# A change to a kernel

A Trainium2 kernel in Tile. Each change is traced through the code before it is run; then its result is given, and at the end why.

## The inputs

From the reference program:

~~~python
D_MODEL = 1024
BATCH = 1
SEQ = 1024
DEPTH = 2
ATTN_HEADS = 8
ATTN_KV_HEADS = 2
ATTN_HEAD_DIM = D_MODEL // ATTN_HEADS
ATTN_WIDTH = ATTN_HEADS * ATTN_HEAD_DIM
ATTN_KV_WIDTH = ATTN_KV_HEADS * ATTN_HEAD_DIM
ATTN_ROT_DIM = ATTN_HEAD_DIM // 4
IDX_HEADS = 8
IDX_DIM = 64
IDX_ROT_DIM = IDX_DIM // 4
INDEX_TOPK = 256
Q_BLOCK = 128
ROPE_THETA = 500000.0
GDN_HEADS = 8
GDN_DK = 128
GDN_DV = 128
GDN_QK_WIDTH = GDN_HEADS * GDN_DK
GDN_WIDTH = GDN_HEADS * GDN_DV
GDN_QKV_WIDTH = 2 * GDN_QK_WIDTH + GDN_WIDTH
CONV_K = 4
CHUNK = 64
N_BRANCH = 2
NORM_EPS = 1e-6
IN_SPLITS = [
    ATTN_WIDTH,
    ATTN_KV_WIDTH,
    ATTN_KV_WIDTH,
    ATTN_WIDTH,
    IDX_HEADS * IDX_DIM,
    IDX_DIM,
    IDX_HEADS,
    GDN_QKV_WIDTH,
    GDN_WIDTH,
    GDN_HEADS,
    GDN_HEADS,
    N_BRANCH * D_MODEL,
]
IN_COLS = sum(IN_SPLITS)
IN_SPLIT_IDX = [sum(IN_SPLITS[:i + 1]) for i in range(len(IN_SPLITS) - 1)]
kernel_name = "hybrid_dsa_gated_deltanet_parallel"
def setup_inputs(seed: int = 0) -> dict:
    key = jax.random.key(seed)
    ks = jax.random.split(key, 12)
    x = jax.random.normal(ks[0], (BATCH, SEQ, D_MODEL), jnp.float32)
    positions = jnp.broadcast_to(jnp.arange(SEQ, dtype=jnp.int32), (BATCH, SEQ))
    norm_gain = 1.0 + 0.02 * jax.random.normal(ks[1], (DEPTH, D_MODEL), jnp.float32)
    w_in = jax.random.normal(ks[2], (DEPTH, D_MODEL, IN_COLS), jnp.float32) * D_MODEL ** -0.5
    conv_w = jax.random.normal(ks[3], (DEPTH, CONV_K, GDN_QKV_WIDTH), jnp.float32) * CONV_K ** -0.5
    a_log = jnp.log(jax.random.uniform(ks[4], (DEPTH, GDN_HEADS), jnp.float32, 1.0, 16.0))
    dt = jnp.exp(jax.random.uniform(ks[5], (DEPTH, GDN_HEADS), jnp.float32,
                                    math.log(1e-3), math.log(1e-1)))
    dt_bias = dt + jnp.log(-jnp.expm1(-dt))
    gdn_norm_gain = 1.0 + 0.02 * jax.random.normal(ks[6], (DEPTH, GDN_DV), jnp.float32)
    idx_k_gain = 1.0 + 0.02 * jax.random.normal(ks[7], (DEPTH, IDX_DIM), jnp.float32)
    w_out = jax.random.normal(ks[8], (DEPTH, D_MODEL, D_MODEL), jnp.float32) * D_MODEL ** -0.5
    final_gain = 1.0 + 0.02 * jax.random.normal(ks[9], (D_MODEL,), jnp.float32)
    return {"x": x, "positions": positions, "norm_gain": norm_gain, "w_in": w_in,
            "conv_w": conv_w, "a_log": a_log, "dt_bias": dt_bias,
            "gdn_norm_gain": gdn_norm_gain, "idx_k_gain": idx_k_gain,
            "w_out": w_out, "final_gain": final_gain}
def setup_inputs(seed=0):
    import zlib
    import numpy as np
    out = dict(_drawn_inputs(seed))
    spreads = {}
    factors = {'norm_gain': 3.334, 'gdn_norm_gain': 6.059, 'idx_k_gain': 8.0, 'final_gain': 2.848}
    for name, (base, spread) in spreads.items():
        noise = np.random.default_rng([zlib.crc32(name.encode()), seed]).standard_normal(out[name].shape)
        drawn = base * np.exp(spread * noise) if base else spread * noise
        out[name] = __import__('jax').numpy.asarray(drawn.astype(out[name].dtype))
    for name, factor in factors.items():
        out[name] = (out[name] * factor).astype(out[name].dtype)
    return out
~~~

## The kernel

This version passes the check below. Parts that the changes do not touch are left out, as marked.

~~~python
import math
from contextlib import ExitStack
import numpy as np
import concourse.bass as bass
import concourse.tile as tile
from concourse import mybir
from concourse._compat import with_exitstack
import concourse._compat as _compat
def _warn_once_fixed(msg, *args, **kwargs):
    kwargs.pop("level", None)
_compat.warn_once_per_call_stack = _warn_once_fixed
_compat.log.warn_once_per_call_stack = _warn_once_fixed
try:
    bass.log.warn_once_per_call_stack = _warn_once_fixed
except Exception:
    pass
F32 = mybir.dt.float32
F32R = mybir.dt.float32r
F16 = mybir.dt.float16
BF16 = mybir.dt.bfloat16
I32 = mybir.dt.int32
AF = mybir.ActivationFunctionType
OP = mybir.AluOpType
AX = mybir.AxisListType
PSUM = bass.MemoryType.PSUM
DRAM = bass.MemoryType.DRAM
P = 128
S = 1024
D = 1024
T = S // P
KT = D // P
HEADS = 8
KVH = 2
GROUP = HEADS // KVH
IDXH = 8
IDXD = 64
TOPK = 256
EPS = 1e-6
THETA = 500000.0
C_Q, C_K, C_V, C_ZA, C_IDX, C_QKVB, C_ZB, C_BETA, C_GA, C_GB = (
    0, 1024, 1280, 1536, 2560, 3144, 6216, 7240, 7256, 8280)
IDXW = 600
BIG = 3.0e38
MASKED = -1.0e30
SEL = list(range(TOPK // P, T))
SEL_STAGES = [([7], [6]), ([5, 2], [4, 3])]
SEL_ROOM = max(sum((t + 1) * P for t in a + b) for a, b in SEL_STAGES)
def ap(t, offset, dims):
    return bass.AP(tensor=t.tensor, offset=t.offset + offset, ap=dims)
class Trunk:
    def __init__(self, ctx, tc, args):
        self.tc, self.nc = tc, tc.nc
        (self.x, self.positions, self.norm_gain, self.w_in, self.conv_w, self.a_log, self.dt_bias,
         self.gdn_gain, self.idx_gain, self.w_out, self.final_gain, self.out) = args
        self.depth = self.w_in.shape[0]
        self.const = ctx.enter_context(tc.tile_pool(name="const", bufs=1))
        self.dram = ctx.enter_context(tc.tile_pool(name="scratch", bufs=1, space=DRAM))
        self.psum = ctx.enter_context(tc.tile_pool(name="psum", bufs=2, space=PSUM))
        self.act = ctx.enter_context(tc.tile_pool(name="act", bufs=1))
        self.small = ctx.enter_context(tc.tile_pool(name="small", bufs=2))
    def big(self):
        return self.psum.tile([P, 1024], F32, name="big", bufs=2)
    def tr(self):
        return self.psum.tile([P, 512], F32, name="tr", bufs=2)
    def rsqrt(self, v, n):
        nc = self.nc
        y = self.small.tile([P, n], F32, name="rs_y")
        t = self.small.tile([P, n], F32, name="rs_t")
        yi = y.bitcast(I32)
        nc.vector.tensor_scalar(yi, v.bitcast(I32), 1, None, op0=OP.logical_shift_right)
        nc.vector.tensor_scalar(yi, yi, -1.0, float(0x5F3759DF), op0=OP.mult, op1=OP.add)
        for _ in range(3):
            nc.vector.tensor_mul(t, y, y)
            nc.vector.scalar_tensor_tensor(t, t, -0.5, v, op0=OP.mult, op1=OP.mult)
            nc.vector.scalar_tensor_tensor(y, t, 1.5, y, op0=OP.add, op1=OP.mult)
        return y
    def split(self, hi, lo, src):
        self.nc.scalar.copy(hi, src)
        self.nc.vector.tensor_sub(lo, src, hi.bitcast(F32))
    def constants(self):
        nc, c = self.nc, self.const
        self.ident = c.tile([P, P], F32, name="ident")
        nc.gpsimd.memset(self.ident, 0.0)
        nc.gpsimd.affine_select(self.ident, self.ident, pattern=[[-1, P]], compare_op=OP.not_equal, fill=1.0,
                                base=0, channel_multiplier=1)
        self.ones = c.tile([P, 1], F32, name="ones")
        nc.gpsimd.memset(self.ones, 1.0)
        def tri(name, fill_in, fill_out, cm, step, base, dtype=F32):
            m = c.tile([P, P], dtype, name=name)
            nc.gpsimd.memset(m, fill_in)
            nc.gpsimd.affine_select(m, m, pattern=[[step, P]], compare_op=OP.is_ge, fill=fill_out, base=base,
                                    channel_multiplier=cm)
            return m
        self.tri_in = tri("tri_in", 1.0, 0.0, -1, 1, 0)
        self.tri_out = tri("tri_out", 1.0, 0.0, 1, -1, -1)
        self.tri_mid = c.tile([P, P], F32, name="tri_mid")
        nc.vector.tensor_copy(self.tri_mid[64:], self.tri_in[64:])
        nc.vector.tensor_scalar(self.tri_mid[:64], self.tri_out[:64], -1.0, None, op0=OP.mult)
        self.mask_ji = tri("mask_ji", 0.0, MASKED, -1, 1, 0)
        self.causal_sel = tri("causal_sel", BIG, -BIG, 1, -1, 0)
        self.causal01 = c.tile([P, 2 * P], BF16, name="causal01")
        nc.gpsimd.memset(self.causal01, 0.0)
        nc.gpsimd.affine_select(self.causal01[:, P:], self.causal01[:, P:], pattern=[[-1, P]],
                                compare_op=OP.is_ge, fill=MASKED, base=0, channel_multiplier=1)
        self.xinit = c.tile([P, 8, 32], F32, name="xinit")
        nc.gpsimd.memset(self.xinit, 0.0)
        for q in range(4):
            nc.gpsimd.affine_select(self.xinit[32 * q:32 * q + 32], self.xinit[32 * q:32 * q + 32],
                                    pattern=[[1, 8], [-1, 32]], compare_op=OP.not_equal, fill=1.0, base=8 * q,
                                    channel_multiplier=0)
        self.rope_tables()
        self.feat, self.ig, self.nexpa, self.dtb = [], [], [], []
        for l in range(self.depth):
            rows = c.tile([P, P], F32, name=f"rows{l}")
            nc.sync.dma_start(out=rows[0:96], in_=self.conv_w[l].rearrange("j (t c) -> (j t) c", c=P))
            nc.sync.dma_start(out=rows[96:104], in_=self.norm_gain[l].rearrange("(t c) -> t c", c=P))
            nc.sync.dma_start(out=rows[104:105], in_=self.gdn_gain[l][None, :])
            pt = self.tr()
            nc.tensor.transpose(pt[:, :105], rows[:105], self.ident[:105, :105])
            f = c.tile([P, 105], F32, name=f"feat{l}")
            nc.vector.tensor_copy(f, pt[:, :105])
            nc.vector.tensor_scalar(f[:, 104:105], f[:, 104:105], 0.25, None, op0=OP.mult)
            self.feat.append(f)
            g = c.tile([P, IDXD], F32, name=f"ig{l}")
            nc.sync.dma_start(out=g, in_=ap(self.idx_gain[l], 0, [[0, P], [1, IDXD]]))
            self.ig.append(g)
            al = c.tile([P, 8], F32, name=f"al{l}")
            nc.sync.dma_start(out=al, in_=ap(self.a_log[l], 0, [[0, P], [1, 8]]))
            nc.scalar.activation(al, al, AF.Exp)
            nc.vector.tensor_scalar(al, al, -1.0, None, op0=OP.mult)
            self.nexpa.append(al)
            db = c.tile([P, 8], F32, name=f"db{l}")
            nc.sync.dma_start(out=db, in_=ap(self.dt_bias[l], 0, [[0, P], [1, 8]]))
            self.dtb.append(db)
    def rope_tables(self):
        nc, c = self.nc, self.const
        rot_a, rot_i = 32, 16
        freqs = np.concatenate([
            np.float32(THETA) ** (-np.arange(0, r, 2, dtype=np.float32) / np.float32(r)) for r in (rot_a, rot_i)
        ]).astype(np.float32)
        n = len(freqs)
        self.cos = c.tile([P, T, n], F32, name="cos")
        self.sin = c.tile([P, T, n], F32, name="sin")
        with self.tc.tile_pool(name="rope", bufs=1) as w:
            pos_i = w.tile([P, T], I32, name="pos_i")
            nc.sync.dma_start(out=pos_i, in_=self.positions.rearrange("b (t p) -> p (b t)", p=P))
            pos = w.tile([P, T], F32, name="pos")
            nc.vector.tensor_copy(pos, pos_i)
            inv = w.tile([P, n], F32, name="inv")
            for i, f in enumerate(freqs):
                nc.gpsimd.memset(inv[:, i:i + 1], float(f))
            r = w.tile([P, T, n], F32, name="r")
            nc.vector.tensor_mul(r, pos[:, :, None].to_broadcast([P, T, n]), inv[:, None, :].to_broadcast([P, T, n]))
            k = w.tile([P, T, n], F32, name="k")
# ... lines 155 to 162 left out
            t = w.tile([P, T, n], F32, name="t")
# ... lines 164 to 171 left out
    def rope(self, pool, v, tok, which, heads):
        nc = self.nc
        sl, half = which
        nt = tok.stop - tok.start
        shape = [P, nt, heads, half]
        co = self.cos[:, tok, None, sl].to_broadcast(shape)
        si = self.sin[:, tok, None, sl].to_broadcast(shape)
        x1, x2 = v[..., 0:half], v[..., half:2 * half]
        a = pool.tile(shape, F32, name="rope_a", bufs=2)
        b = pool.tile(shape, F32, name="rope_b", bufs=2)
# ... lines 182 to 187 left out
    def norm_stats(self, pool, xs, ssq):
        for t in range(T):
            junk = pool.tile([P, D], F32, name="sq_junk", bufs=2)
            self.nc.scalar.activation(junk, xs[t], AF.Square, accum_out=ssq[:, t:t + 1])
    def make_h(self, l, pool, xs):
        nc = self.nc
        ht = [self.act.tile([P, KT, S], F32R, name=n) for n in ("hi_t", "lo_t")]
        for t in range(T):
            ssq = self.small.tile([P, 1], F32, name="n_ssq")
            junk = pool.tile([P, D], F32, name="sq_junk", bufs=2)
            nc.scalar.activation(junk, xs[t], AF.Square, accum_out=ssq)
            nc.vector.tensor_scalar(ssq, ssq, 1.0 / D, EPS, op0=OP.mult, op1=OP.add)
            rstd = self.rsqrt(ssq, 1)
            hn = pool.tile([P, D], F32, name="hn", bufs=2)
            nc.vector.tensor_scalar(hn, xs[t], rstd, None, op0=OP.mult)
            for half in range(2):
# ... lines 204 to 207 left out
                g = pool.tile([P, 4, P], F32, name="hg", bufs=2)
                gain = self.feat[l][:, 96 + 4 * half:100 + 4 * half, None].to_broadcast([P, 4, P])
                nc.vector.tensor_mul(g, pt.rearrange("p (k t) -> p k t", k=4), gain)
                ks = slice(4 * half, 4 * half + 4)
                ts = slice(t * P, (t + 1) * P)
                self.split(ht[0][:, ks, ts], ht[1][:, ks, ts], g)
        return ht
    def w_tiles(self, pool, srcs, n, bufs):
        nc = self.nc
        raw = pool.tile([P, 512], F32, name="w_raw", bufs=3)
        for o, w, a in srcs:
            dst = raw[:, o:o + w]
            if len(a.shape) == 3:
                dst = dst.rearrange("p (k c) -> p k c", k=a.shape[1])
            nc.sync.dma_start(out=dst, in_=a)
        hi = pool.tile([P, 512], F32R, name="w_hi", bufs=bufs)
        lo = pool.tile([P, 512], F32R, name="w_lo", bufs=bufs)
        self.split(hi[:, :n], lo[:, :n], raw[:, :n])
        return hi, lo
    def proj_tokens(self, pool, w, pieces, act, evac, bufs=10):
        nc = self.nc
# ... lines 229 to 244 left out
    def proj_feat(self, pool, w, c0, act, bufs=4):
# ... lines 246 to 251 left out
        for k in range(KT):
            cs = slice((k % 4) * P, (k % 4 + 1) * P)
            for i, (a, b) in enumerate(((0, 0), (0, 1), (1, 0))):
                for half in range(2):
                    hs = slice(half * 512, half * 512 + 512)
                    nc.tensor.matmul(acc[:, hs], ws[k // 4][a][:, cs], act[b][:, k, hs], start=k == 0 and i == 0,
                                     stop=k == KT - 1 and i == 2)
        return acc
    def token_phase(self, l, ht):
        nc, tc = self.nc, self.tc
        w = self.w_in[l]
        dr = self.dram
        self.qs = dr.tile([S, D], F32, name="qs")
        self.ks = dr.tile([S, 256], F32, name="ks")
        self.vs = dr.tile([S, 256], F32, name="vs")
        self.scs = {t: dr.tile([P, (t + 1) * P], F32, name=f"sc{t}") for t in SEL}
        with tc.tile_pool(name="tok", bufs=1) as p:
            raw = p.tile([P, T, IDXW], F32, name="idx_raw")
            for i in range(2):
                pieces = [(C_IDX, 300)] if i == 0 else [(C_IDX + 300, 284), (C_BETA, 16)]
                self.proj_tokens(p, w, pieces, ht, lambda t, a, i=i: nc.scalar.copy(raw[:, t, 300 * i:300 * i + 300], a))
            self.decays(l, p, raw)
            self.index_scores(l, p, raw)
            def evac(t, a, chunk):
                st = p.tile([P, 512], F32, name="stage", bufs=3)
                nc.scalar.copy(st, a)
                rows = slice(t * P, (t + 1) * P)
                heads = 4 if chunk < 2 else 2
                v = st[:, :heads * P].rearrange("p (o h d) -> p o h d", o=1, d=P)
                self.rope(p, v, slice(t, t + 1), self.rope_a, heads)
                if chunk < 2:
                    nc.sync.dma_start(out=self.qs[rows, chunk * 512:chunk * 512 + 512], in_=st)
                else:
                    nc.sync.dma_start(out=self.ks[rows], in_=st[:, :256])
                    nc.sync.dma_start(out=self.vs[rows], in_=st[:, 256:])
            for ch in range(3):
                self.proj_tokens(p, w, [(512 * ch, 512)], ht, lambda t, a, ch=ch: evac(t, a, ch))
    def decays(self, l, p, raw):
        nc = self.nc
        sm = self.small
        shape = [P, T, 8]
        mk = lambda n: sm.tile(shape, F32, name=n, bufs=1)
        self.beta = mk("beta")
        nc.scalar.activation(self.beta, raw[:, :, 584:592], AF.Exp, scale=-1.0)
        nc.vector.tensor_scalar(self.beta, self.beta, 1.0, None, op0=OP.add)
        nc.vector.reciprocal(self.beta, self.beta)
        z, u, w1, d, q = (mk(f"sp_{i}") for i in range(5))
        nc.vector.tensor_add(z, raw[:, :, 592:600], self.dtb[l][:, None, :].to_broadcast(shape))
        nc.vector.tensor_scalar(u, z, -1.0, None, op0=OP.mult)
# ... lines 301 to 311 left out
        nc.vector.tensor_add(w1, w1, d)
        g = mk("g")
        nc.vector.scalar_tensor_tensor(g, z, 0.0, w1, op0=OP.max, op1=OP.add)
        nc.vector.tensor_mul(g, g, self.nexpa[l][:, None, :].to_broadcast(shape))
        g2 = g.rearrange("p t h -> p (t h)")
        pt = self.tr()
        for i, m in enumerate((self.tri_in, self.tri_out, self.tri_mid)):
            nc.tensor.matmul(pt[:, 64 * i:64 * i + 64], m, g2, start=True, stop=True)
        self.egc, self.egs, self.ngm = mk("egc"), mk("egs"), mk("ngm")
        f = lambda t: t.rearrange("p t h -> p (t h)")
        nc.scalar.activation(f(self.egc), pt[:, 0:64], AF.Exp)
# ... lines 323 to 325 left out
        for i, m in enumerate((self.tri_mid, self.tri_in)):
            pr = self.tr()
            nc.tensor.matmul(pr[:64, :P], g2, m, start=True, stop=True)
            row = sm.tile([64, P], F32, name=f"row{i}", bufs=1)
            nc.vector.tensor_copy(row, pr[:64, :P])
            scr = self.dram.tile([T, 8, P], F32, name=f"rows{i}")
            nc.sync.dma_start(out=scr.rearrange("t h c -> (t h) c"), in_=row)
            self.rows.append(scr)
    def index_scores(self, l, p, raw):
        nc = self.nc
        shape = [P, T, 8]
        wi = self.small.tile(shape, F32, name="w_idx", bufs=1)
        nc.vector.tensor_scalar(wi, raw[:, :, 576:584], IDXH ** -0.5 * IDXD ** -0.5, None, op0=OP.mult)
        kd = p.tile([P, T, 2, IDXD], F32, name="kd")
        kn = kd[:, :, 0, :]
        sq = p.tile([P, T, IDXD], F32, name="k_sq")
        kr = raw[:, :, 512:576]
        nc.vector.tensor_mul(sq, kr, kr)
        ssq = self.small.tile([P, T], F32, name="k_ssq")
        nc.vector.tensor_reduce(ssq, sq, axis=AX.X, op=OP.add)
        nc.vector.tensor_scalar(ssq, ssq, 1.0 / IDXD, EPS, op0=OP.mult, op1=OP.add)
        r = self.rsqrt(ssq, T)
        kshape = [P, T, IDXD]
        nc.vector.tensor_mul(kn, kr, r[:, :, None].to_broadcast(kshape))
# ... lines 350 to 352 left out
        kh = p.tile([P, S], F32R, name="k_hi")
        kl = p.tile([P, S], F32R, name="k_lo")
# ... lines 355 to 363 left out
        for t in SEL:
            qd = p.tile([P, IDXH, 2, IDXD], F32, name="qd", bufs=2)
            src = raw[:, t, 0:512].rearrange("p (h d) -> p h d", d=IDXD)
            nc.gpsimd.tensor_copy(qd[:, :, 0, :], src)
            nc.gpsimd.tensor_copy(qd[:, :, 1, :], src)
            qi = p.tile([P, IDXH, P], F32R, name="qi", bufs=2)
            for half in range(2):
                pt = self.tr()
                for i in range(4):
                    nc.tensor.transpose(pt[:, i * P:(i + 1) * P], qd[:, 4 * half + i].rearrange("p a d -> p (a d)"),
                                        self.ident)
                dst = qi[:, 4 * half:4 * half + 4, :].rearrange("p h t -> p (h t)")
# ... lines 376 to 378 left out
            sc = p.tile([P, S], F32, name="sc", bufs=2)
            for h in range(IDXH):
# ... lines 381 to 385 left out
                rel = p.tile([P, S], F32, name="relu", bufs=2)
# ... lines 387 to 394 left out
    def select(self, p):
        self.masks = {t: self.dram.tile([P, (t + 1) * P], BF16, name=f"mask{t}") for t in SEL}
        for on_dve, on_act in SEL_STAGES:
            yield from self.select_stage(p, on_dve + on_act, len(on_dve))
    def select_stage(self, p, blocks, n_dve):
        nc = self.nc
        nb = len(blocks)
        room = p.tile([P, SEL_ROOM], F32, name="scores", bufs=1)
# ... lines 403 to 408 left out
        mk = lambda n, dt=F32: self.small.tile([P, 4], dt, name=n, bufs=1)[:, :nb]
        cnt, sgn, tau, dec = mk("t_cnt"), mk("t_sgn"), mk("t_tau"), mk("t_dec", I32)
        bits, cand, neg, ncand = mk("t_bits", I32), mk("t_cand", I32), mk("t_neg", I32), mk("t_ncand", I32)
        f = lambda a, i: a[:, i:i + 1].bitcast(F32)
        def count(i, thr, op):
            junk = p.tile([P, S], F16, name="t_junk", bufs=1)
            nc.vector.tensor_scalar(junk[:, :sc[i].shape[1]], sc[i], thr, 0.0, op0=op, op1=OP.add,
                                    accum_out=cnt[:, i:i + 1])
# ... lines 417 to 424 left out
        for b in range(30, -1, -1):
            nc.vector.tensor_scalar(cand, bits, 1 << b, None, op0=OP.bitwise_or)
            nc.vector.tensor_scalar(ncand[:, n_dve:], cand[:, n_dve:], -2 ** 31, None, op0=OP.bitwise_xor)
            for i in range(n_dve, nb):
                n = sc[i].shape[1]
                junk = p.tile([P, S], F16, name="t_junk2", bufs=1)
# ... lines 431 to 440 left out
            yield
        lo, far = mk("t_lo", I32), mk("t_far", I32)
        nc.vector.tensor_scalar(lo, bits, 0xFFFF, None, op0=OP.bitwise_and)
        nc.vector.tensor_scalar(lo, lo, 1.0, None, op0=OP.add)
        nc.vector.tensor_scalar(far, bits, 0x7FFF0000, None, op0=OP.bitwise_and)
        nc.vector.tensor_scalar(cand, lo, 0x10000, None, op0=OP.bitwise_and)
        nc.vector.tensor_tensor(far, far, cand, op=OP.add)
        nc.vector.tensor_scalar(lo, lo, 0xFFFF, None, op0=OP.bitwise_and)
        nc.vector.tensor_tensor(far, far, lo, op=OP.bitwise_or)
        nc.vector.tensor_scalar(lo, neg, 31, None, op0=OP.logical_shift_left)
        nc.vector.tensor_tensor(far, far, lo, op=OP.bitwise_or)
        up, step = mk("t_up", I32), mk("t_step", I32)
        nc.vector.tensor_tensor(step, far, bits, op=OP.bitwise_xor)
        nc.vector.tensor_scalar(lo, neg, -1.0, None, op0=OP.mult)
        nc.vector.tensor_tensor(lo, lo, step, op=OP.bitwise_and)
        nc.vector.tensor_tensor(bits, bits, lo, op=OP.bitwise_xor)
        nc.vector.tensor_tensor(up, bits, step, op=OP.bitwise_xor)
        yield
        for i in range(nb):
            count(i, f(up, i), OP.is_ge)
        nc.vector.tensor_scalar(dec, cnt, float(TOPK), None, op0=OP.is_ge)
        nc.vector.tensor_scalar(dec, dec, -1.0, None, op0=OP.mult)
        nc.vector.tensor_tensor(dec, dec, step, op=OP.bitwise_and)
        nc.vector.tensor_tensor(bits, bits, dec, op=OP.bitwise_xor)
        yield
        for i in range(nb):
            count(i, f(bits, i), OP.is_gt)
        rest = mk("t_rest")
        nc.vector.tensor_scalar(rest, cnt, -1.0, float(TOPK), op0=OP.mult, op1=OP.add)
        yield
        for i, t in enumerate(blocks):
            n = (t + 1) * P
            thr = f(bits, i)
            eq = p.tile([P, S], F16, name="t_junk", bufs=1)
            run = p.tile([P, S], F16, name="t_run", bufs=1)
            nc.vector.tensor_scalar(eq[:, :n], sc[i], thr, None, op0=OP.is_equal)
            nc.vector.tensor_tensor_scan(run[:, :n], eq[:, :n], eq[:, :n], 0.0, op0=OP.add, op1=OP.bypass)
            nc.vector.scalar_tensor_tensor(eq[:, :n], run[:, :n], rest[:, i:i + 1], eq[:, :n], op0=OP.is_gt,
                                           op1=OP.mult)
            nc.vector.scalar_tensor_tensor(run[:, :n], sc[i], thr, eq[:, :n], op0=OP.is_lt, op1=OP.max)
            msk = p.tile([P, S], BF16, name="t_junk", bufs=1)
            nc.vector.tensor_scalar(msk[:, :n], run[:, :n], MASKED, None, op0=OP.mult)
            nc.sync.dma_start(out=self.masks[t], in_=msk[:, :n])
            yield
    def gated(self, l, wp, p, ht, cz, cg, name):
        nc = self.nc
        w = self.w_in[l]
        z = self.proj_feat(wp, w, cz, ht)
        th = p.tile([P, S], F32, name="th", bufs=1)
        nc.scalar.activation(th, z, AF.Tanh, scale=0.5)
        b = p.tile([P, S], F32, name=name, bufs=1)
        nc.vector.scalar_tensor_tensor(b, th, 1.0, z, op0=OP.add, op1=OP.mult)
        g = self.proj_feat(wp, w, cg, ht)
        th = p.tile([P, S], F32, name="th", bufs=1)
        nc.scalar.activation(th, g, AF.Tanh, scale=0.5)
        nc.vector.scalar_tensor_tensor(b, th, 1.0, b, op0=OP.add, op1=OP.mult)
        return b
    def feature_phase(self, l, ht):
        nc, tc = self.nc, self.tc
        self.ya = self.dram.tile([HEADS, P, S], F32, name="ya_gate")
        self.yb = self.dram.tile([HEADS, P, S], F32, name="yb")
        with tc.tile_pool(name="feat_w", bufs=1) as wp, tc.tile_pool(name="feat", bufs=1) as p:
            xt = []
            for i in range(2):
                a = p.tile([P, T, P], F32, name=f"xt{i}")
                nc.gpsimd.memset(a, 0.0)
                if i == 0:
                    xf = p.tile([P, T, 64], F32, name="xf")
                    nc.gpsimd.memset(xf, 0.0)
                xt.append((a, xf))
            sel = self.select(p)
            def background(n):
                for _ in range(n):
                    next(sel, None)
            for h in range(HEADS):
                self.gdn_head(l, wp, p, ht, h, xt[h % 2], background)
            for _ in sel:
                pass
            for f in range(HEADS):
                b = self.gated(l, wp, p, ht, C_ZA + f * P, C_GA + f * P, "gate")
                nc.sync.dma_start(out=self.ya[f], in_=b)
    def gdn_head(self, l, wp, p, ht, h, xt, background):
        nc = self.nc
        w = self.w_in[l]
        feat = self.feat[l]
        XT, XF = xt
        kf = p.tile([P, S], F32, name="kf", bufs=2)
        qf = p.tile([P, S], F32, name="qf", bufs=1)
        vv = p.tile([P, S], F32, name="vv", bufs=1)
        for base, dst in ((1024, kf), (0, qf), (2048, vv)):
            ct = (base + h * P) // P
            cw = lambda j: feat[:, 24 * j + ct:24 * j + ct + 1]
            ps = self.proj_feat(wp, w, C_QKVB + base + h * P, ht)
            xp = p.tile([P, S + 4], F32, name="xp", bufs=1)
            nc.gpsimd.memset(xp[:, 0:4], 0.0)
            nc.scalar.copy(xp[:, 4:], ps)
            nc.scalar.activation(dst, ps, AF.Copy, scale=cw(3))
            for j in range(3):
                nc.vector.scalar_tensor_tensor(dst, xp[:, 1 + j:1 + j + S], cw(j), dst, op0=OP.mult, op1=OP.add)
            th = p.tile([P, S], F32, name="th", bufs=1)
            nc.scalar.activation(th, dst, AF.Tanh, scale=0.5)
            nc.vector.scalar_tensor_tensor(dst, th, 1.0, dst, op0=OP.add, op1=OP.mult)
            background(2)
        pss = self.tr()
        for i, src in enumerate((kf, qf)):
            sq = p.tile([P, S], F32, name="th", bufs=1)
            nc.scalar.activation(sq, src, AF.Square)
            for c in range(T):
                nc.tensor.matmul(pss[:, 8 * i + c:8 * i + c + 1], sq[:, c * P:(c + 1) * P], self.ones, start=True, stop=True)
        sm = self.small
        v16 = sm.tile([P, 16], F32, name="g_v16")
        nc.vector.tensor_scalar(v16, pss[:, :16], 1.0, 4 * EPS, op0=OP.mult, op1=OP.add)
        rr = self.rsqrt(v16, 16)
        rk, rq = rr[:, 0:8], rr[:, 8:16]
        mk = lambda n: sm.tile([P, T], F32, name=n)
        beta, egc, egs, ngm = (a[:, :, h] for a in (self.beta, self.egc, self.egs, self.ngm))
        br, nc_, nce, rq2 = mk("g_br"), mk("g_nc"), mk("g_nce"), mk("g_rq2")
        nc.vector.tensor_mul(br, beta, rk)
        nc.vector.scalar_tensor_tensor(nc_, br, -1.0, rk, op0=OP.mult, op1=OP.mult)
        nc.vector.tensor_mul(nce, nc_, egc)
        nc.vector.tensor_scalar(br, br, 0.5, None, op0=OP.mult)
        nc.vector.tensor_scalar(rq, rq, P ** -0.5, None, op0=OP.mult)
        nc.vector.tensor_mul(rq2, rq, rq)
        ptc = self.tr()
        nc.tensor.transpose(ptc[:T, :P], nc_, self.ident)
        crow = sm.tile([T, P], F32, name="g_crow")
        nc.scalar.copy(crow, ptc[:T, :P])
        cscr = self.dram.tile([T * 4, 32], F32, name="cscr", bufs=2)
        nc.sync.dma_start(out=cscr.rearrange("(t b) i -> t (b i)", b=4), in_=crow)
        ccomp = sm.tile([P, 32], F32, name="g_ccomp")
        for q in range(4):
            nc.sync.dma_start(out=ccomp[32 * q:32 * q + 32], in_=cscr)
        E = p.tile([P, T, P], F32, name="wide", bufs=1)
        nc.sync.dma_start(out=E, in_=ap(self.rows[0], h * P, [[0, P], [8 * P, T], [1, P]]))
        nc.vector.tensor_add(E, E, self.mask_ji[:, None, :].to_broadcast([P, T, P]))
        for c in range(T):
            nc.scalar.activation(E[:, c], E[:, c], AF.Exp, bias=ngm[:, c:c + 1])
        qd = p.tile([P, T, P], F32, name="qdec", bufs=2)
        nc.sync.dma_start(out=qd, in_=ap(self.rows[1], h * P, [[0, P], [8 * P, T], [1, P]]))
        nc.scalar.activation(qd, qd, AF.Exp)
        egt = mk("g_egt")
        nc.vector.tensor_copy(egt, qd[:, :, P - 1])
        nc.vector.tensor_mul(qd, qd, qf.rearrange("p (c t) -> p c t", c=T))
        kdec = p.tile([P, T, P], F32, name="kdec", bufs=2)
        vb = p.tile([P, T, P], F32, name="vb", bufs=2)
        for src, dst, col in ((kf, kdec, egs), (vv, vb, br)):
            for half in range(2):
                pt = self.tr()
                for i in range(4):
                    c = 4 * half + i
                    nc.tensor.transpose(pt[:, i * P:(i + 1) * P], src[:, c * P:(c + 1) * P], self.ident)
                cs = slice(4 * half, 4 * half + 4)
                nc.vector.tensor_mul(dst[:, cs], pt.rearrange("p (c d) -> p c d", c=4),
                                     col[:, cs, None].to_broadcast([P, 4, P]))
        H = p.tile([P, T, P], F32, name="H", bufs=1)
        A = p.tile([P, T, P], F32, name="A", bufs=2)
        for c in range(0, T, 2):
            pg = self.tr()
            for i in range(2):
                cs = slice((c + i) * P, (c + i + 1) * P)
                for j, a in enumerate((kf, qf)):
                    o0 = 256 * i + P * j
                    nc.tensor.matmul(pg[:, o0:o0 + P], kf[:, cs], a[:, cs], start=True, stop=True)
            pg4 = pg.rearrange("p (c a i) -> p c a i", c=2, a=2)
            nc.vector.tensor_mul(H[:, c:c + 2], pg4[:, :, 0], E[:, c:c + 2])
            nc.vector.tensor_mul(A[:, c:c + 2], pg4[:, :, 1], E[:, c:c + 2])
        self.inverse(p, H, nc_, ccomp, XT, XF)
        background(2)
        o = p.tile([P, T, P], F32, name="o", bufs=1)
        osq = sm.tile([P, T], F32, name="g_osq")
        st = None
        for c in range(T):
            cs = slice(c * P, (c + 1) * P)
            if st is None:
                r = vb[:, c]
            else:
                pk = self.psum.tile([P, P], F32, name="ch", bufs=1)
                nc.tensor.matmul(pk, kf[:, cs], st, start=True, stop=True)
                r = p.tile([P, P], F32, name="g_r", bufs=2)
                nc.vector.scalar_tensor_tensor(r, pk, nce[:, c:c + 1], vb[:, c], op0=OP.mult, op1=OP.add)
            pu = self.psum.tile([P, P], F32, name="ch", bufs=1)
            nc.tensor.matmul(pu, XT[:, c], r, start=True, stop=True)
            u = p.tile([P, P], F32, name="g_u", bufs=2)
            nc.vector.tensor_copy(u, pu)
            if c < T - 1:
                pn = self.psum.tile([P, P], F32, name="ch", bufs=1)
                nc.tensor.matmul(pn, kdec[:, c], u, start=True, stop=True)
                new = p.tile([P, P], F32, name="g_s", bufs=2)
                if st is None:
                    nc.vector.tensor_copy(new, pn)
                else:
                    nc.vector.scalar_tensor_tensor(new, st, egt[:, c:c + 1], pn, op0=OP.mult, op1=OP.add)
            po = self.psum.tile([P, P], F32, name="oc", bufs=1)
            if st is not None:
                nc.tensor.matmul(po, qd[:, c], st, start=True, stop=False)
            nc.tensor.matmul(po, A[:, c], u, start=st is None, stop=True)
            junk = p.tile([P, P], F32, name="g_junk", bufs=1)
            nc.scalar.activation(junk, po, AF.Square, accum_out=osq[:, c:c + 1])
            nc.scalar.copy(o[:, c], po)
            st = new
        background(2)
        b = self.gated(l, wp, p, ht, C_ZB + h * P, C_GB + h * P, "gate")
        ms = mk("g_ms")
        nc.vector.tensor_mul(ms, osq, rq2)
        nc.vector.tensor_scalar(ms, ms, 1.0 / P, EPS, op0=OP.mult, op1=OP.add)
        rs = self.rsqrt(ms, T)
        nc.vector.tensor_mul(rs, rs, rq)
        nc.vector.tensor_mul(o, o, rs[:, :, None].to_broadcast([P, T, P]))
        for half in range(2):
            pt = self.tr()
            for i in range(4):
                nc.tensor.transpose(pt[:, i * P:(i + 1) * P], o[:, 4 * half + i], self.ident)
            bs = b[:, half * 512:half * 512 + 512]
            nc.vector.scalar_tensor_tensor(bs, pt, feat[:, 104:105], bs, op0=OP.mult, op1=OP.mult)
        nc.sync.dma_start(out=self.yb[h], in_=b)
    def inverse(self, p, H, nc_, ccomp, XT, XF):
        nc = self.nc
        hs = self.dram.tile([T, 4, 32, 32], F32, name="hscr", bufs=2)
        for b in range(4):
            bs = slice(32 * b, 32 * b + 32)
            nc.sync.dma_start(out=hs[:, b].rearrange("c j i -> j c i"), in_=H[bs, :, bs])
        ln = p.tile([P, 32, 32], F32, name="wide", bufs=1)
        for q in range(4):
            nc.sync.dma_start(out=ln[32 * q:32 * q + 32], in_=hs.rearrange("c b j i -> (c b) j i"))
        nc.vector.tensor_mul(ln, ln, ccomp[:, None, :].to_broadcast([P, 32, 32]))
        nc.vector.memset(ln.rearrange("p j i -> p (j i)")[:, 0:1024:33], 1.0)
        X = p.tile([P, 8, 32], F32, name="xc", bufs=1)
        nc.vector.tensor_copy(X, self.xinit)
        for i in range(1, 32):
            tmp = p.tile([P, 8, 32], F32, name="xtmp", bufs=1)
            nc.vector.tensor_mul(tmp[:, :, :i + 1], X[:, :, :i + 1],
                                 ln[:, None, :i + 1, i].to_broadcast([P, 8, i + 1]))
            nc.vector.tensor_reduce(X[:, :, i], tmp[:, :, :i + 1], axis=AX.X, op=OP.add)
        xs = self.dram.tile([4, T, 4, 8, 32], F32, name="xscr", bufs=2)
        nc.sync.dma_start(out=xs.rearrange("q c b k i -> (q c b) (k i)"), in_=X.rearrange("p k i -> p (k i)"))
        for b in range(4):
            for q in range(4):
                r0 = 32 * b + 8 * q
                nc.sync.dma_start(out=XT[r0:r0 + 8, :, 32 * b:32 * b + 32],
                                  in_=xs[q, :, b].rearrange("c k i -> k c i"))
        for b in range(3):
            bs = slice(32 * b, 32 * b + 32)
            co = 32 if b == 1 else 0
            nc.vector.transpose(XF[bs, :, co:co + 32], XT[bs, :, bs])
        ncb = lambda sl, n: nc_[sl, :, None].to_broadcast([sl.stop - sl.start, T, n])
        y2 = p.tile([P, T, 32], F32, name="y2", bufs=1)
        for b in (0, 2):
            k, m = slice(32 * b, 32 * b + 32), slice(32 * b + 32, 32 * b + 64)
            py = self.tr()
            for c in range(T):
                nc.tensor.matmul(py[m, 32 * c:32 * c + 32], H[k, c, m], XF[k, c, 0:32], start=True, stop=True)
            nc.vector.tensor_mul(y2[m], py[m, :256].rearrange("p (c i) -> p c i", c=T), ncb(m, 32))
        for b in (0, 2):
            k, m = slice(32 * b, 32 * b + 32), slice(32 * b + 32, 32 * b + 64)
            pz = self.tr()
            for c in range(T):
                nc.tensor.matmul(pz[k, 32 * c:32 * c + 32], y2[m, c], XT[m, c, m], start=True, stop=True)
            nc.scalar.copy(XT[k, :, m], pz[k, :256].rearrange("p (c i) -> p c i", c=T))
        m = slice(32, 64)
        pw = self.tr()
        for c in range(T):
            nc.tensor.matmul(pw[m, 32 * c:32 * c + 32], XT[m, c, m], y2[m, c], start=True, stop=True)
        nc.scalar.copy(XF[m, :, 0:32], pw[m, :256].rearrange("p (c i) -> p c i", c=T))
        k, m = slice(0, 64), slice(64, 128)
        py = self.tr()
        for c in range(T):
            nc.tensor.matmul(py[m, 64 * c:64 * c + 64], H[k, c, m], XF[k, c], start=True, stop=True)
        y3 = p.tile([P, T, 64], F32, name="y3", bufs=1)
        nc.vector.tensor_mul(y3[m], py[m].rearrange("p (c i) -> p c i", c=T), ncb(m, 64))
        pz = self.tr()
        for c in range(T):
            nc.tensor.matmul(pz[k, 64 * c:64 * c + 64], y3[m, c], XT[m, c, m], start=True, stop=True)
        nc.scalar.copy(XT[k, :, m], pz[k].rearrange("p (c i) -> p c i", c=T))
    def attention(self, l):
        nc, tc = self.nc, self.tc
        scale = P ** -0.5
        mx = [self.act.tile([P, KT, S], F32R, name=n) for n in ("hi_t", "lo_t")]
        with tc.tile_pool(name="att", bufs=1) as p:
            kt = [p.tile([P, KVH, S], F32R, name=n) for n in ("kt_hi", "kt_lo")]
            vt = [p.tile([P, T, 256], F32R, name=n) for n in ("vt_hi", "vt_lo")]
            with tc.tile_pool(name="att_load", bufs=1) as lp:
                vraw = lp.tile([P, T, 256], F32, name="raw")
                nc.sync.dma_start(out=vraw, in_=self.vs.rearrange("(t p) c -> p t c", p=P))
                self.split(vt[0], vt[1], vraw)
                kraw = lp.tile([P, T, 256], F32, name="raw")
# ... lines 726 to 734 left out
            for t in range(T):
                n = (t + 1) * P
                ts = slice(t * P, (t + 1) * P)
                qraw = p.tile([P, D], F32, name="qraw", bufs=2)
                nc.sync.dma_start(out=qraw, in_=self.qs[ts])
                ga = p.tile([P, HEADS, P], F32, name="ga", bufs=2)
                nc.sync.dma_start(out=ga, in_=self.ya[:, :, ts].rearrange("h p t -> p h t"))
                yb = p.tile([P, HEADS, P], F32, name="yb_t", bufs=2)
                nc.sync.dma_start(out=yb, in_=self.yb[:, :, ts].rearrange("h p t -> p h t"))
                if t in SEL:
                    mask = p.tile([P, S], BF16, name="mask", bufs=2)
# ... lines 746 to 748 left out
                for g in range(KVH):
                    qt = [p.tile([P, GROUP, P], F32R, name=nm, bufs=2) for nm in ("qt_hi", "qt_lo")]
# ... lines 751 to 756 left out
                    pr = p.tile([P, GROUP, S], F32, name="pr", bufs=2)
                    for i in range(GROUP):
# ... lines 759 to 764 left out
                        mval = self.small.tile([P, 1], F32, name="a_max", bufs=4)
                        row = pr[:, i, :n]
                        nc.vector.tensor_tensor_reduce(row, ps[:, :n], mask[:, :n], 1.0, -BIG, OP.add, OP.max, mval)
                        nmax = self.small.tile([P, 1], F32, name="a_nmax", bufs=4)
                        nc.vector.tensor_scalar(nmax, mval, -scale, None, op0=OP.mult)
                        den = self.small.tile([P, 1], F32, name="a_den", bufs=4)
# ... lines 771 to 773 left out
                    po = self.psum.tile([P, 512], F32, name="oc", bufs=1)
                    for j in range(t + 1):
# ... lines 776 to 778 left out
                        pth = p.tile([P, 512], F32R, name="pt_hi", bufs=3)
                        ptl = p.tile([P, 512], F32R, name="pt_lo", bufs=3)
# ... lines 781 to 785 left out
                    mix = p.tile([P, GROUP, P], F32, name="mix", bufs=2)
# ... lines 787 to 789 left out
                    self.split(mx[0][:, hs, ts], mx[1][:, hs, ts], mix)
        return mx
    def run(self):
        nc, tc = self.nc, self.tc
        self.constants()
        xscr = self.dram.tile([S, D], F32, name="xscr_layer")
        src = self.x.rearrange("b s d -> (b s) d")
        with tc.tile_pool(name="first", bufs=1) as p:
            xs = []
            for t in range(T):
                a = p.tile([P, D], F32, name="x", bufs=T)
                nc.sync.dma_start(out=a, in_=src[t * P:(t + 1) * P])
                xs.append(a)
            ht = self.make_h(0, p, xs)
        for l in range(self.depth):
            self.token_phase(l, ht)
            self.feature_phase(l, ht)
            mx = self.attention(l)
            with tc.tile_pool(name="outp", bufs=1) as p:
                xs = []
                for t in range(T):
                    a = p.tile([P, D], F32, name="x", bufs=T)
                    nc.sync.dma_start(out=a, in_=src[t * P:(t + 1) * P])
                    xs.append(a)
                def evac(t, a, ch):
                    s = xs[t][:, ch * 512:ch * 512 + 512]
                    nc.vector.tensor_add(s, s, a)
                for ch in range(2):
                    self.proj_tokens(p, self.w_out[l], [(512 * ch, 512)], mx, lambda t, a, ch=ch: evac(t, a, ch))
                if l + 1 < self.depth:
                    for t in range(T):
                        nc.sync.dma_start(out=xscr[t * P:(t + 1) * P], in_=xs[t])
                    src = xscr
                    ht = self.make_h(l + 1, p, xs)
                else:
                    self.finish(p, xs)
    def finish(self, p, xs):
        nc = self.nc
        out = self.out.rearrange("b s d -> (b s) d")
        fgain = p.tile([P, D], F32, name="fgain")
        nc.sync.dma_start(out=fgain, in_=ap(self.final_gain, 0, [[0, P], [1, D]]))
        for t in range(T):
            ssq = self.small.tile([P, 1], F32, name="n_ssq")
            junk = p.tile([P, D], F32, name="sq_junk", bufs=2)
            nc.scalar.activation(junk, xs[t], AF.Square, accum_out=ssq)
            nc.vector.tensor_scalar(ssq, ssq, 1.0 / D, EPS, op0=OP.mult, op1=OP.add)
            rstd = self.rsqrt(ssq, 1)
            y = p.tile([P, D], F32, name="hn", bufs=2)
            nc.vector.scalar_tensor_tensor(y, xs[t], rstd, fgain, op0=OP.mult, op1=OP.mult)
            nc.sync.dma_start(out=out[t * P:(t + 1) * P], in_=y)
@with_exitstack
def kernel_body(ctx, tc, *args):
    Trunk(ctx, tc, args).run()
_INS = ["x", "positions", "norm_gain", "w_in", "conv_w", "a_log", "dt_bias", "gdn_norm_gain", "idx_k_gain",
        "w_out", "final_gain"]
_OUTS = [((1, S, D), "float32")]
def kernel(**inputs):
# ... lines 847 to 850 left out
    for name in _INS:
        a = np.ascontiguousarray(inputs[name])
        arrays[f"in_{name}_dram"] = a
        args.append(nc.dram_tensor(f"in_{name}_dram", a.shape, mybir.dt.from_np(a.dtype), kind="ExternalInput").ap())
    for i, (shape, dtype) in enumerate(_OUTS):
        args.append(nc.dram_tensor(f"out_{i}_dram", shape, mybir.dt.from_np(np.dtype(dtype)),
# ... lines 857 to 859 left out
    r = _run(nc, [arrays], core_ids=[0])
    return r.results[0]["out_0_dram"]
~~~

## The check

Each version is built for the chip and then run in the instruction-level simulator with its race detector on. The run must end, and the outputs must be finite and agree with the reference within bounds. A version can fail by a data race, a semaphore race, a deadlock, NaN or inf, wrong values, a read of memory that it has not written, or a refusal by the build. The simulator fills memory that was never written with NaN and refuses most reads of bytes that still belong to an earlier tile. Tile gives a tile its slot at its first write; tiles of one tag take their slots in the order in which the code first writes them, while other ready work may be reordered; a deadlock over slots is found when the kernel is built.

## Change 1, to the kernel above

~~~diff
--- before.py
+++ after.py
@@ -62,9 +62,10 @@
         return self.psum.tile([P, 1024], F32, name="big", bufs=2)
     def tr(self):
         return self.psum.tile([P, 512], F32, name="tr", bufs=2)
-    def rsqrt(self, v, n):
-        nc = self.nc
-        y = self.small.tile([P, n], F32, name="rs_y")
+    def rsqrt(self, v, n, y=None):
+        nc = self.nc
+        if y is None:
+            y = self.small.tile([P, n], F32, name="rs_y")
         t = self.small.tile([P, n], F32, name="rs_t")
         yi = y.bitcast(I32)
         nc.vector.tensor_scalar(yi, v.bitcast(I32), 1, None, op0=OP.logical_shift_right)
@@ -512,14 +513,20 @@
             def background(n):
                 for _ in range(n):
                     next(sel, None)
-            for h in range(HEADS):
-                self.gdn_head(l, wp, p, ht, h, xt[h % 2], background)
+            heads = {}
+            for h in range(HEADS + 1):
+                if h:
+                    self.gdn_chunks(p, heads[h - 1], background)
+                if h < HEADS:
+                    heads[h] = self.gdn_front(l, wp, p, ht, h, xt[h % 2], background)
+                if h:
+                    self.gdn_finish(l, wp, p, ht, heads.pop(h - 1))
             for _ in sel:
                 pass
             for f in range(HEADS):
                 b = self.gated(l, wp, p, ht, C_ZA + f * P, C_GA + f * P, "gate")
                 nc.sync.dma_start(out=self.ya[f], in_=b)
-    def gdn_head(self, l, wp, p, ht, h, xt, background):
+    def gdn_front(self, l, wp, p, ht, h, xt, background):
         nc = self.nc
         w = self.w_in[l]
         feat = self.feat[l]
@@ -550,7 +557,7 @@
         sm = self.small
         v16 = sm.tile([P, 16], F32, name="g_v16")
         nc.vector.tensor_scalar(v16, pss[:, :16], 1.0, 4 * EPS, op0=OP.mult, op1=OP.add)
-        rr = self.rsqrt(v16, 16)
+        rr = self.rsqrt(v16, 16, sm.tile([P, 16], F32, name="g_rr"))
         rk, rq = rr[:, 0:8], rr[:, 8:16]
         mk = lambda n: sm.tile([P, T], F32, name=n)
         beta, egc, egs, ngm = (a[:, :, h] for a in (self.beta, self.egc, self.egs, self.ngm))
@@ -606,6 +613,10 @@
             nc.vector.tensor_mul(A[:, c:c + 2], pg4[:, :, 1], E[:, c:c + 2])
         self.inverse(p, H, nc_, ccomp, XT, XF)
         background(2)
+        return dict(h=h, kf=kf, qd=qd, kdec=kdec, vb=vb, A=A, XT=XT, nce=nce, egt=egt, rq=rq, rq2=rq2)
+    def gdn_chunks(self, p, hd, background):
+        nc, sm = self.nc, self.small
+        kf, qd, kdec, vb, A, XT, nce, egt = (hd[k] for k in ("kf", "qd", "kdec", "vb", "A", "XT", "nce", "egt"))
         o = p.tile([P, T, P], F32, name="o", bufs=1)
         osq = sm.tile([P, T], F32, name="g_osq")
         st = None
@@ -639,8 +650,13 @@
             nc.scalar.copy(o[:, c], po)
             st = new
         background(2)
+        hd.update(o=o, osq=osq)
+    def gdn_finish(self, l, wp, p, ht, hd):
+        nc = self.nc
+        h, o, osq, rq, rq2 = (hd[k] for k in ("h", "o", "osq", "rq", "rq2"))
+        feat = self.feat[l]
         b = self.gated(l, wp, p, ht, C_ZB + h * P, C_GB + h * P, "gate")
-        ms = mk("g_ms")
+        ms = self.small.tile([P, T], F32, name="g_ms")
         nc.vector.tensor_mul(ms, osq, rq2)
         nc.vector.tensor_scalar(ms, ms, 1.0 / P, EPS, op0=OP.mult, op1=OP.add)
         rs = self.rsqrt(ms, T)
~~~

### Trace

1. The diff, hunk by hunk.
- `rsqrt` gains an optional `y`; without it, tag `rs_y` in `small` (bufs=2) is used as before.
- `feature_phase`: the loop order becomes chunks(h-1), front(h), finish(h-1), for h = 0..8.
- `gdn_head` is renamed `gdn_front`.
- `rr` moves from `rs_y` to a new tag `g_rr`, [128,16] fp32, in `small`.
- `gdn_front` returns its tiles; `gdn_chunks` starts at `o` (bufs=1) and `g_osq`.
- `gdn_finish` takes `o`, `osq`, `rq`, `rq2`; `g_ms` is allocated directly as [128,8].
No explicit semaphore is touched.

2. The order by hand. h=0: front0. h=1: chunks0, front1, finish0. h=2: chunks1, front2, finish1. h=5: chunks4, front5, finish4. h=8: chunks7, finish7. Compared with the old order, only finish(h-1) and front(h) swap. The tiles whose life grows are the ones finish reads: `o`, `osq`, `rq`, `rq2`. Each now lives across front(h).

3. The name `new` on the last chunk. At c=7, `if c < T - 1` is false, and `st = new` reuses the `new` of c=6. That name is local to the loop, which moved whole into `gdn_chunks`, so it is bound. The other names there are `kf, qd, kdec, vb, A, XT, nce, egt`, all unpacked from `hd`, plus `p`, `sm`, `nc` and `background`. `gdn_finish` uses `feat`, `h`, `wp` and `ht`, all bound. No name is missing.

4. `rq` in `g_rr`. Does a later write need the slot while `rq` waits for its reader? The writer is `rsqrt` in front(h): `tensor_scalar(yi, v.bitcast(I32), 1, ...)` covers all 16 columns first. The pool `small` has bufs=2.
- front0 takes slot A, front1 takes slot B.
- finish0 reads A in `tensor_mul(rs, rs, rq)`.
- front2 needs a slot, and finish0 comes before it in program order, so A is released. Finish1 reads B before front3.
At most two are live. With the old `rs_y` tag, three would have been live at finish0: rr0, rr1 and `rs`, with `tensor_mul(rs, rs, rq)` needing rr0 and `rs` together. The new tag removes that, and `rs_y` now holds only `rs` in this phase. `y.bitcast(I32)` applies to the same kind of object as before, a `small.tile` result.

5. `rq2` (`g_rq2`, via `mk`, bufs=2). It is written by `tensor_mul(rq2, rq, rq)` in front(h) and read by `tensor_mul(ms, osq, rq2)` in finish(h). Front0 and front1 fill both slots, finish0 frees one, and front2 follows. At the end, front7 follows finish5, and finish6 and finish7 drain. Two slots cover it.

6. `osq` and `o`. `g_osq` is written per column by `accum_out=osq[:, c:c + 1]` for c = 0..7, so all 8 columns are written before finish reads them. `o` has one slot. Chunks0 writes it, front1 allocates no tag `o`, finish0 reads it, then chunks1 writes the next one. Can the first write of o(1) block something finish0 needs? Chunks1's `nc.scalar.copy(o[:, 0], po)` waits for finish0's transposes of o(0). Those need `rs`, `b` and `tr` slots, none of which depends on chunks1. The wait points backwards in program order only.

7. Single-slot tags inside front(h): `qf`, `vv`, `xp`, `th`, `wide`, `H`, `xc`, `xtmp`, `y2`, `y3`. Is any of them read by finish(h-1) from an earlier write?
- `qf`'s last reads are `tensor_mul(qd, qd, qf...)` and the `pg` matmuls, both inside front.
- `th` in finish is a fresh tile in `gated`, written by `activation(th, z, AF.Tanh)` before its read. The sequence of `th` tiles is front1's five, then finish0's two, each consumed before the next is written.
- `gate` is written in finish, stored by `dma_start(out=self.yb[h], in_=b)`, and released before the next finish.
None crosses the swapped boundary.

8. Double-slot tags written in front and read by chunks: `kf`, `qdec`, `kdec`, `vb`, `A`, `g_nce`, `g_egt`. Chunks(h-1) precedes front(h), so each is consumed before the next is written, and the live count stays within 2.

9. `XT` and the shared `XF`. `xt` holds (xt0, xf) and (xt1, xf), persistent tiles with no rotation. Front(h) writes XT[h%2], and chunks(h) reads it in `matmul(pu, XT[:, c], r)`. Front(h+1) writes the other one. Front(h+2) rewrites it after chunks(h) in program order, and Tile's access history gives the write-after-read wait. `XF` is used only in `inverse`, whose calls keep the order 0, 1, ..., 7. Finish touches neither tile.

10. PSUM. `big` is 2 × 2 banks, `tr` 2 × 1, `ch` 1 and `oc` 1: 8 banks, unchanged. Does a PSUM tile span a boundary? `po` of c=7 is read by the Square and the copy inside chunks. `pss` is read into `v16` inside front. In `gated`, `z` is consumed by the `b` computation before `g` is read, which needs at most two `big` slots. Each `pt` in finish is consumed in its own trip. The body of `proj_feat` is partly left out; its arguments are the same as before. The `po` group, `start=True` on `qd` and then `start=st is None`, is untouched. The Trainium skill, "PSUM — Partial Sum Buffer", warns that a second start in the same bank clears the first group's bits. `oc` has its own bank and only chunks writes it in this phase.

11. The generator. `background` is called in the order front (2+2+2+2), chunks (2), front, and so on, the same interleave as before. Finish has no call. The select tags in SBUF are `t_*` and `scores`, distinct from the tags in steps 4 to 8. Parts of `select_stage` are left out; its position relative to front and chunks does not move.

12. Values and space. Finish(h-1) uses `h` from its own dictionary for `C_ZB + h * P`, `C_GB + h * P` and `self.yb[h]`, so head 0's gate meets head 0's `o`. `heads.pop(h - 1)` returns the dictionary that `hd.update(o=o, osq=osq)` changed. All eight `yb[h]` are written before `attention`. The arithmetic is unchanged. The only growth is the new tag `g_rr`: 16 × 4 bytes × 2 slots = 128 bytes per partition before padding, while the largest `rs_y` tile shrinks from 16 columns to 8; the total is not formed here.

13. Weighing. No fault was found on any schedule. The riskiest new access is `tensor_mul(rs, rs, rq)` in finish(h-1), which reads `rq` after front(h) has run its own `rsqrt`. The line `self.rsqrt(v16, 16, sm.tile([P, 16], F32, name="g_rr"))` closes it, with two slots for two live tiles. What remains possible is a slot cycle from the scheduler's reordering, or a build refusal for the small extra space. The version is expected to pass.

Verdict before the run: it passes the check (chance of passing: 88 in 100).

### Result

The version passed the check.

## Why change 1 passed

A near version deadlocked:

~~~text
DeadlockException: Deadlock detected!
Tile rs_y_4238 (needed by I-4240, InstTensorScalarPtr from kernel.py::70) is waiting for a slot of tag 'rs_y' (without tag= or offset=, a tile's tag is its name) of pool 'small' (bufs=2); all of that tag's slots are held by rs_y_2984, rs_y_3777.
Tile qdec_5725 (needed by I-5726, InstDMACopy from kernel.py::585) is waiting for a slot of tag 'qdec' (without tag= or offset=, a tile's tag is its name) of pool 'feat' (bufs=2); all of that tag's slots are held by qdec_3822, qdec_4775.
[cut]
~~~

From that version to this one:

~~~diff
--- before.py
+++ after.py
@@ -63,7 +63,8 @@
     def tr(self):
         return self.psum.tile([P, 512], F32, name="tr", bufs=2)
-    def rsqrt(self, v, n):
-        nc = self.nc
-        y = self.small.tile([P, n], F32, name="rs_y")
+    def rsqrt(self, v, n, y=None):
+        nc = self.nc
+        if y is None:
+            y = self.small.tile([P, n], F32, name="rs_y")
         t = self.small.tile([P, n], F32, name="rs_t")
         yi = y.bitcast(I32)
@@ -557,5 +558,5 @@
         v16 = sm.tile([P, 16], F32, name="g_v16")
         nc.vector.tensor_scalar(v16, pss[:, :16], 1.0, 4 * EPS, op0=OP.mult, op1=OP.add)
-        rr = self.rsqrt(v16, 16)
+        rr = self.rsqrt(v16, 16, sm.tile([P, 16], F32, name="g_rr"))
         rk, rq = rr[:, 0:8], rr[:, 8:16]
         mk = lambda n: sm.tile([P, T], F32, name=n)
~~~

The change puts front(h) between chunks(h-1) and finish(h-1), so `rq` of head h-1 must outlive the next head's `rsqrt`. Its last reader is `nc.vector.tensor_mul(rs, rs, rq)`. The deciding rule is Tile's, and the message names the tag, the pool and the slot count: tiles of one tag share `bufs` slots, here 2 in `small`, and a tile holds its slot until its last access, read or write, is done.

In the near version `rr` and `rs` both carry tag `rs_y`. Front0 and front1 fill both slots. `rs` of finish0 needs a third. Head 0's slot is freed only by the multiply that needs `rs`; head 1's only by finish1, whose `o` (one slot) cannot be written until finish0's transposes have read head 0's `o`. The message shows this: `rs_y_4238` waits while `rs_y_2984` and `rs_y_3777` hold both slots, likely `rs` and the `rr` of heads 0 and 1. The `qdec` wait is likely a consequence. The build found the cycle, so no program resulted.

The original kernel ran each head's finish before the next front, so only `rr` and `rs` were live. Here `self.rsqrt(v16, 16, sm.tile([P, 16], F32, name="g_rr"))` gives `rr` its own two slots: front(h+1) reuses the slot that finish(h-1), earlier in the code, released.

The trace in hindsight. Step 4 decided it: it counted two live `g_rr` tiles for two slots and three live tiles under the old `rs_y` tag, the shortage the near version's message reports. Step 6 lists `b` among what finish0's transposes need, which is false: they read `o` and write `tr` tiles, and `b` enters only in the `scalar_tensor_tensor` after them; the step's conclusion stands. Steps 10 and 11 rested in part on left-out lines of `proj_feat` and `select_stage`; step 12 left the space total unformed. The pass settles both doubts of step 13 for this build: no slot cycle arose from scheduling, and the added `g_rr` slots fit. A run on the chip: not run.

To carry over. When a reordering keeps one iteration's tile alive across the next iteration's work, count the live tiles of its tag against `bufs`, including results of a shared helper such as `rsqrt` that take the same tag.
